# A change to a kernel

A Trainium2 kernel in raw Bass for eight cores. Each change is traced through the code before it is run; then its result is given, and at the end why.

## The inputs

From the reference program:

~~~python
D_MODEL = 1024
BATCH = 8
SEQ = 4096
DEPTH = 4
DEC_BATCH = 8
DEC_SEQ = 64
PAST_LEN = 2048
CHUNK = 64
D_MIX = D_MODEL
D_CONV = D_MIX // 2
D_POOL = D_MIX - D_CONV
CONV_WIDTH = 31
POOL_WINDOWS = (2, 4, 8, 16)
N_POOL_GROUPS = len(POOL_WINDOWS)
POOL_GROUP = D_POOL // N_POOL_GROUPS
MAX_POOL = max(POOL_WINDOWS)
D_FF = 4 * D_MODEL
PLE_DIM = 256
EPS = 1e-6
kernel_name = "hybrid_conv_pool_stream_step"
def setup_inputs(seed: int = 0) -> dict:
    key = jax.random.key(seed)
    ks = jax.random.split(key, 24)
    f32 = jnp.float32
    nrm = lambda k, s, sc: (jax.random.normal(k, s, f32) * sc).astype(f32)
    return {
        "x_prompt": nrm(ks[0], (BATCH, SEQ, D_MODEL), 1.0),
        "x_sample": nrm(ks[1], (DEC_BATCH, DEC_SEQ, D_MODEL), 1.0),
        "p_prompt": nrm(ks[2], (DEPTH, BATCH, SEQ, PLE_DIM), 1.0),
        "p_sample": nrm(ks[3], (DEPTH, DEC_BATCH, DEC_SEQ, PLE_DIM), 1.0),
        "cache_conv": nrm(ks[4], (DEPTH, DEC_BATCH, CONV_WIDTH - 1, D_CONV), 1.0),
        "cache_pool": nrm(ks[5], (DEPTH, DEC_BATCH, MAX_POOL - 1, D_POOL), 1.0),
        "w_in": nrm(ks[6], (DEPTH, D_MODEL, 2 * D_CONV + D_POOL), D_MODEL ** -0.5),
        "conv_w": nrm(ks[7], (DEPTH, CONV_WIDTH, D_CONV), CONV_WIDTH ** -0.5),
        "conv_b": nrm(ks[8], (DEPTH, D_CONV), 0.02),
        "ln_g": 1.0 + nrm(ks[9], (DEPTH, D_CONV), 0.05),
        "ln_b": nrm(ks[10], (DEPTH, D_CONV), 0.02),
        "pool_w": nrm(ks[11], (DEPTH, N_POOL_GROUPS, POOL_GROUP, POOL_GROUP), POOL_GROUP ** -0.5),
        "pool_scale": 1.0 + nrm(ks[12], (DEPTH, D_POOL), 0.05),
        "w_out": nrm(ks[13], (DEPTH, D_MIX, D_MODEL), D_MIX ** -0.5),
        "g_mix": 1.0 + nrm(ks[14], (DEPTH, D_MODEL), 0.05),
        "g_ffn": 1.0 + nrm(ks[15], (DEPTH, D_MODEL), 0.05),
        "g_ple": 1.0 + nrm(ks[16], (DEPTH, D_MODEL), 0.05),
        "w_ff1": nrm(ks[17], (DEPTH, D_MODEL, D_FF), D_MODEL ** -0.5),
        "w_ff2": nrm(ks[18], (DEPTH, D_FF, D_MODEL), D_FF ** -0.5),
        "w_ple": nrm(ks[19], (DEPTH, PLE_DIM, D_MODEL), PLE_DIM ** -0.5),
        "w_gate": nrm(ks[20], (DEPTH, D_MODEL, D_MODEL), D_MODEL ** -0.5),
        "g_final": 1.0 + nrm(ks[21], (D_MODEL,), 0.05),
    }
~~~

## The kernel

This version passes the check below. Parts that the changes do not touch are left out, as marked.

~~~python
import collections
import contextlib
import itertools
import numpy as np
import concourse.bass as bass
import concourse.mybir as mybir
from concourse.bass_utils import run_bass_kernel_spmd
F32 = mybir.dt.float32
BF16 = mybir.dt.bfloat16
ALU = mybir.AluOpType
AF = mybir.ActivationFunctionType
AX = mybir.AxisListType
# ... lines 13 to 16 left out
DEC = 64
DEPTH = 4
# ... lines 19 to 22 left out
T = 512
NTILE = SEQ // T
UW = 2048
POOL_W = (2, 4, 8, 16)
P = 8
N = T // P
NS = DEC // P
NG = 32
CH = 16
# ... lines 32 to 35 left out
C_GMIX, C_GFFN, C_GPLE, C_LG, C_LB, C_PS = 0, 8, 16, 24, 28, 32
# ... lines 37 to 40 left out
NI = NTILE * DEPTH
ITEMS = [(t, l) for l in range(DEPTH) for t in range(NTILE)]
INDEX = {it: i for i, it in enumerate(ITEMS)}
FIRST = [min(i for i in range(NI) if ITEMS[i][1] == l) for l in range(DEPTH)]
LEAVES = [i + 2 >= NI or ITEMS[i + 2][0] != ITEMS[i][0] for i in range(NI)]
OUT_AT = list(itertools.accumulate(int(v) for v in LEAVES))
NF = 5
# ... lines 48 to 53 left out
    for n_ in range(NCV):
        CV_SLOT[32 * (FIRST[l_ - 1] + 1) + n_ * 32 * (FIRST[l_] - FIRST[l_ - 1] - 2) // NCV] = (l_, n_)
class Plan:
    def __init__(self, kind):
        self.kind = kind
# ... lines 59 to 65 stand in the diff
class Steps:
    def __init__(self, sem, names, last=()):
        self.sem = sem
        self.names = tuple(names.split())
        self.last = tuple(last)
        self.count = 0
    def at(self, l, name):
        if name in self.last:
            return len(self.names) * DEPTH + self.last.index(name) + 1
        return len(self.names) * l + self.names.index(name) + 1
    def mark(self, inst, l, name):
        self.count += 1
        assert self.count == self.at(l, name), (name, l, self.count)
        inst.then_inc(self.sem, 1)
def tile_of(i):
    return ITEMS[i][0]
def layer_of(i):
    return ITEMS[i][1]
def plan_of(j):
    if j < 1:
        return Plan("first")
    if layer_of(j - 1) == DEPTH - 1:
        return Plan("result")
    return Plan("fresh" if LEAVES[j - 1] else "normal")
# ... lines 90 to 99 left out
def build_program():
# ... lines 101 to 108 left out
    pp = din("pp", [DEPTH, NTILE, 2, 128, T]); psm = din("psm", [DEPTH, 2, 128, DEC])
    cc = din("cc", [DEPTH, 128, NG * 4]); cpl = din("cpl", [DEPTH, 128, 4 * P * 2])
# ... lines 111 to 113 left out
    yp = dout("yp", [NTILE, KD, 128, T]); ys = dout("ys", [128, KD * DEC])
    ncp = dout("ncp", [DEPTH, 128, 4 * P * 4]); npp = dout("npp", [DEPTH, 128, 4 * P * 2])
    ncs = dout("ncs", [DEPTH, 128, 4 * P * 4]); nps = dout("nps", [DEPTH, 128, 4 * P * 2])
# ... lines 117 to 119 left out
    with contextlib.ExitStack() as st:
        def sb(name, shape, dt):
            return st.enter_context(nc.sbuf_tensor(name, list(shape), dt))
        def sem(name):
            return st.enter_context(nc.semaphore(name))
# ... lines 125 to 127 left out
        ffr = [sb("ffr%d" % i, [128, UW], BF16) for i in range(NF)]
        mxr = [sb("mxr%d" % i, [128, UW], BF16) for i in range(NM)]
        plw = sb("plw", [128, UW], BF16)
        wpl = sb("wpl", [128, 512], BF16)
        smr = [sb("smr%d" % i, [128, SW], BF16) for i in range(2)]
        pt = sb("pt", [128, 2, T], BF16)
        c2 = sb("c2", [128, NG, 4 + N], BF16)
# ... lines 135 to 141 stand in the diff
        sq1 = [sb("sqg%d" % i, [128, T], BF16) for i in range(2)]
        acc0 = sb("acc0", [128, T], F32); acc1 = sb("acc1", [128, T], F32)
        r0 = sb("r0", [128, T], F32)
        tg = [sb("tg%d" % i, [128, T], F32) for i in range(3)]
        mn = sb("mn", [128, N], F32); m2 = sb("m2", [128, N], F32); rs = sb("rs", [128, N], F32)
        tab = sb("tab", [128, NCOL], F32); cbt = sb("cbt", [128, DEPTH * NG], F32)
        ones_d = sb("ones_d", [128, 128], BF16); ones_b = sb("ones_b", [128, 128], BF16)
        epsb = sb("epsb", [128, 1], F32)
        invcnt = sb("invcnt", [128, 4, P, 2], F32); fx = sb("fx", [128, P, 2], F32)
        hist_c = sb("hist_c", [128, DEPTH, NG, 4], BF16)
        hist_u = sb("hist_u", [128, DEPTH, 4, P, 2], F32)
        tail = sb("tail", [128, 4, P, 4], F32)
        xS = sb("xS", [128, KD, DEC], F32); hS = sb("hS", [128, KD, DEC], BF16)
        hidS = sb("hidS", [128, 32, DEC], BF16); sqS = sb("sqS", [128, KD, DEC], BF16)
# ... lines 156 to 166 stand in the diff
        tailS = sb("tailS", [128, 4 * P, 4], F32)
        pS = sb("pS", [128, 2, DEC], BF16)
        hcS = sb("hcS", [128, NG * 4], F32); huS = sb("huS", [128, 4, P, 2], F32); hoS = sb("hoS", [128, 4, P, 2], F32)
        bank = [st.enter_context(nc.psum_tensor("bank%d" % i, [128, 512], F32)) for i in range(8)]
        bkF, bkM, bkT, bkS = bank[0:3], bank[3:6], bank[6], bank[7]
# ... lines 172 to 174 left out
        wff = [sem("wff%d" % i) for i in range(NF)]; wmx = [sem("wmx%d" % i) for i in range(NM)]
        wsm = [sem("wsm%d" % i) for i in range(2)]; wpw = sem("wpw"); wpe = sem("wpe")
        ffl = [[sem("ffl%d%d" % (a, i)) for i in range(NF)] for a in range(2)]
# ... lines 178 to 180 left out
        xl = [[sem("xl%d%d" % (s, i)) for i in range(2)] for s in range(2)]
        ptl = sem("ptl"); cmv = sem("cmv"); xmv = sem("xmv"); yst = [sem("yst%d" % i) for i in range(2)]
        tlo = sem("tlo"); npo = sem("npo")
        pF, pG, pW, pC, pL, pQ, pO = [sem("p" + n) for n in "FGWCLQO"]
# ... lines 185 to 187 left out
        aT, aGl, aU, aHc, aHu, aSc, aSu = [sem("a" + n) for n in ("T", "Gl", "U", "Hc", "Hu", "Sc", "Su")]
        aRl, aLq, aLm, aLr, aSi, aPm, aTl = [sem("a" + n) for n in ("Rl", "Lq", "Lm", "Lr", "Si", "Pm", "Tl")]
        dH = {k: sem("dH" + k) for k in "mfgy"}
        dF, dXG, dXO, dTP, dSq, dC, dTl, dCv = [sem("d" + n) for n in ("F", "XG", "XO", "TP", "Sq", "C", "Tl", "Cv")]
        dL2, dV, dSb, dMu, dPd, dPx = [sem("d" + n) for n in ("L2", "V", "Sb", "Mu", "Pd", "Px")]
        gA = {k: sem("gA" + k) for k in "mfgy"}
        gS1, gW, gMu, gWS = [sem("g" + n) for n in ("S1", "W", "Mu", "WS")]
        sxl, spl, shc, shu, scm, sxm, sst, sso, sys_ = [sem("s_" + n) for n in ("x", "p", "hc", "hu", "cm", "xm", "st", "so", "ys")]
        sPE, sACT, sDVE = sem("sPE"), sem("sACT"), sem("sDVE")
        tp = Steps(sPE, "st_m ln q st_f st_g ple", ("st_y",))
        ta = Steps(sACT, "sq_m ln_m ex_m tg tl hc hu u su lq mn m2 lnl exl si0 si1 si2 si3 sq_f ln_f ex_f r0 r1 r2 r3 "
                         "sq_g ln_g ex_g tt", ("sq_y", "ln_y", "ex_y"))
        td = Steps(sDVE, "t_m h_m c tl cv s1 s2 sc v v2 sb mu d3 d2 d1 d0 pq xo t_f h_f h2_0 h2_1 h2_2 h2_3 xf t_g h_g tp xg",
                   ("t_y", "y"))
        def tcol(l, base, k):
            c = C_GFIN + k if l is None else l * NV + base + k
            return tab[:, c:c + 1]
# ... lines 205 to 213 left out
        def phases(ap, w):
            return ap.rearrange("p (a n) -> p a n", n=w)
# ... lines 216 to 250 left out
        def load_ff(e, n):
            j, f = divmod(n, 32)
            u = (U_F1 if f < 16 else U_F2 - 16) + f
            if n - NF in range(32):
                stored(e, wff, n - NF)
            if j == 1:
                stored(e, wff, f)
            copied(e, j, u)
            src = wall[0, u] if j == 0 else wb[layer_of(j), u]
            e.dma_start(out=ffr[n % NF][:, :], in_=src).then_inc(ffl[FF_AT[n][0]][n % NF], 16)
# ... lines 261 to 269 left out
        def load_sm(e, n):
            i, m = divmod(n, 4)
            l = layer_of(i)
            if n - 2 in range(4):
                stored(e, wsm, n - 2)
            if i == 1:
                stored(e, wsm, m)
            if l and i == FIRST[l]:
                e.wait_ge(cvs[l % 2], 16 * 4 * ((l + 1) // 2))
            e.dma_start(out=smr[n % 2][:, :], in_=swall[0, m] if i == 0 else swb[l, m]).then_inc(sml[SM_AT[n][0]][n % 2], 16)
        def load_wpl(e, i):
            l = layer_of(i)
            if i == 1:
                e.wait_ge(wpw, 16)
            if l and i == FIRST[l]:
                e.wait_ge(cvp[l % 2], 16 * ((l + 1) // 2))
            e.dma_start(out=wpl[:, :], in_=pwall[0] if i == 0 else pwb[l]).then_inc(wpll[ONE_AT[i][0]], 16)
        def load_plw(e, i):
            if i == 1:
                e.wait_ge(wpe, 16)
            copied(e, i, U_P)
            e.dma_start(out=plw[:, :], in_=wall[0, U_P] if i == 0 else wb[layer_of(i), U_P]).then_inc(pll[ONE_AT[i][0]], 16)
# ... lines 292 to 301 left out
        def write_back(e, j, f):
            p = plan_of(j)
            if j == 0:
                u = (U_F1 if f < 16 else U_F2 - 16) + f
                e.wait_ge(ffl[0][f % NF], 16 * FF_AT[f][1])
                e.dma_start(out=wb[0, u], in_=ffr[f % NF][:, :]).then_inc(wff[f % NF], 16)
# ... lines 308 to 321 left out
        def loads(e, j, f, mine):
# ... lines 323 to 332 left out
            if j + 1 < NI and f in p.c:
                n = 4 * (j + 1) + p.c.index(f)
                if n + 2 < 4 * NI and mine((n + 2) // 4):
                    e.wait_ge(pC, n + 1)
# ... lines 337 to 351 left out
        def mixbank_free(e, j, q):
# ... lines 353 to 358 left out
            elif qp < 24:
                e.wait_ge(dC if qp % 2 else aGl, 4 * (jp + 1) + (qp - 16) // 2 + 1)
# ... lines 361 to 376 left out
        def pe(e):
# ... lines 378 to 380 left out
            def stat_s(l, kind):
                e.wait_ge(sACT, ta.at(l, "sq_" + kind))
# ... lines 383 to 385 left out
            def ff1(j, f):
# ... lines 387 to 390 left out
                e.wait_ge(ffl[FF_AT[u][0]][u % NF], 16 * FF_AT[u][1])
                for mm in range(2):
                    o = 2 * f + mm
                    bk = bkF[(40 * j + o) % 3]
# ... lines 395 to 399 left out
                    if ls is not None:
                        if o == 0:
                            e.wait_ge(sDVE, td.at(ls, "h_f"))
                        elif o % 8 == 0:
                            e.wait_ge(sACT, ta.at(ls, "r%d" % (o // 8 - 1)))
# ... lines 405 to 408 left out
            def ff2(j, f):
# ... lines 410 to 413 left out
                bk = bkF[(40 * j + 32 + m) % 3]
                e.wait_ge(ffl[FF_AT[u][0]][u % NF], 16 * FF_AT[u][1])
# ... lines 416 to 431 left out
            def gate(j, m):
# ... lines 433 to 440 left out
                bk = mixbank(j, 2 * m)
# ... lines 442 to 452 left out
                bk = mixbank(j, 2 * m + 1)
                mixbank_free(e, j, 2 * m + 1)
                if m == 0:
                    e.wait_ge(pll[ONE_AT[i][0]], 16 * ONE_AT[i][1])
                    e.wait_ge(ptl, 16 * (i + 1))
# ... lines 458 to 461 left out
            def ple_s(l):
                e.wait_ge(spl, 16 * (l + 1))
                e.wait_ge(sACT, ta.at(l, "tt"))
# ... lines 465 to 469 left out
            def w_in(j, idx):
# ... lines 471 to 478 left out
                bk = mixbank(j, 16 + idx)
                mixbank_free(e, j, 16 + idx)
                for k in range(KD):
                    if idx == 0:
                        e.wait_ge(dH["m"], 8 * i + k + 1)
                    inst = e.matmul(bk[:, 0:T], lhsT=col2(w, k, mm), rhs=h[s][:, k, :], start=k == 0, stop=k == KD - 1)
                if ls is not None:
# ... lines 486 to 489 left out
                    oo = (idx % 2) * 256 + (idx // 2) * DEC if idx < 8 else (idx - 8) * DEC
                    for k in range(KD):
                        inst = e.matmul(bkS[:, oo:oo + DEC], lhsT=col2(w, k, mm), rhs=hS[:, k, :], start=k == 0, stop=k == KD - 1)
                inst.then_inc(pW, 1)
            def conv(j, m):
                i = j + 1
                ls = sample_mix(j)
                n = 4 * i + m
                w = smr[n % 2]
# ... lines 499 to 505 stand in the diff
                    for k in range(NK):
                        c0 = g * NX * CH + P * (NK - 1 - k) * CH
                        inst = e.matmul(bk[:, g * N:(g + 1) * N], lhsT=w[:, c0:c0 + 128], rhs=c2[:, 4 * g + m, k:k + N],
                                        start=k == 0, stop=k == NK - 1)
                if ls is not None:
                    if m == 0:
                        e.wait_ge(scm, 128 * (ls + 1))
                        e.wait_ge(sACT, ta.at(ls, "u"))
                    for g in range(8):
                        for k in range(NK):
                            c0 = g * NX * CH + P * (NK - 1 - k) * CH
                            oo = (4 * g + m) * NS
                            inst = e.matmul(bkS[:, oo:oo + NS], lhsT=w[:, c0:c0 + 128], rhs=c2S[:, 4 * g + m, k:k + NS],
                                            start=k == 0, stop=k == NK - 1)
                inst.then_inc(pC, 1)
            def ln_stat(j):
# ... lines 522 to 524 left out
                for g in range(8):
                    e.matmul(bkT[:, 0:N], lhsT=ones_b[:, :], rhs=sq0[1][:, g * N:(g + 1) * N], start=g == 0, stop=g == 7)
# ... lines 527 to 535 left out
            def pool_mm(j):
# ... lines 537 to 541 left out
                for g in range(4):
                    bk = mixbank(j, 32 + g)
                    mixbank_free(e, j, 32 + g)
                    e.matmul(bk[:, 0:T], lhsT=wpl[:, g * 128:(g + 1) * 128], rhs=h[s][:, 4 + g, :], start=True, stop=True).then_inc(pQ, 1)
# ... lines 546 to 551 left out
            def w_out(j, m):
# ... lines 553 to 560 left out
                bk = mixbank(j, 36 + m)
# ... lines 562 to 568 left out
                if ls is not None:
                    if m == 0:
                        e.wait_ge(sDVE, td.at(ls, "pq"))
                        e.wait_ge(sACT, ta.at(ls, "si3"))
# ... lines 573 to 623 left out
        def act(e):
# ... lines 625 to 630 left out
            def root(kind, n):
                r = r0
                e.wait_ge(pT[kind], n + 1)
                e.activation(out=r[:, :], in_=bkT[:, 0:T], func=AF.Ln, bias=epsb[:, 0:1]).then_inc(aR[kind], 1)
                e.wait_ge(aR[kind], 2 * n + 1)
                e.activation(out=r[:, :], in_=r[:, :], func=AF.Exp, scale=-0.5).then_inc(aR[kind], 1)
            def square_s(l, kind):
                ta.mark(e.activation(out=sqS[:, :, :], in_=xS[:, :, :], func=AF.Square), l, "sq_" + kind)
            def root_s(l, kind):
                e.wait_ge(sPE, tp.at(l, "st_" + kind))
                ta.mark(e.activation(out=rS[:, :], in_=bkS[:, 0:DEC], func=AF.Ln, bias=epsb[:, 0:1]), l, "ln_" + kind)
                e.wait_ge(sACT, ta.at(l, "ln_" + kind))
                ta.mark(e.activation(out=rS[:, :], in_=rS[:, :], func=AF.Exp, scale=-0.5), l, "ex_" + kind)
            def relu(j, f):
                ls = sample_ff(j)
                for o in (2 * f, 2 * f + 1):
                    e.wait_ge(pF, 40 * j + o + 1)
                    e.activation(out=hid[:, o, :], in_=bkF[(40 * j + o) % 3][:, 0:T], func=AF.Relu).then_inc(aRl, 1)
                    if ls is not None and o % 8 == 7:
                        g = o // 8
                        ta.mark(e.activation(out=hidS[:, 8 * g:8 * g + 8, :], in_=phases(bkS[:, 0:512], DEC), func=AF.Relu), ls, "r%d" % g)
            def gate(j, m):
# ... lines 653 to 656 left out
                e.activation(out=tg[m % 3][:, :], in_=mixbank(j, 2 * m)[:, 0:T], func=AF.Tanh, scale=0.5).then_inc(aT, 1)
            def gate_square(j, k):
                i = j - 1
                if layer_of(i) < DEPTH - 1 and LEAVES[i]:
                    return
                e.wait_ge(dXG, 8 * i + k + 1)
                if layer_of(i) == DEPTH - 1:
                    square("y", results(i) - 1, k, ybuf(k))
                elif not LEAVES[i]:
                    square("m", j + 1, k, x[i % 2][:, k, :])
            def glu(j, m):
                i = j + 1
                e.wait_ge(pW, 12 * i + 2 * m + 1)
                if m == 3:
                    e.wait_ge(dC, 4 * i + 1)
                e.activation(out=tg[m % 3][:, :], in_=mixbank(j, 16 + 2 * m)[:, 0:T], func=AF.Tanh, scale=0.5).then_inc(aGl, 1)
# ... lines 673 to 686 stand in the diff
                e.wait_ge(pW, 12 * i + 9 + m)
                e.activation(out=ub[:, m, :, 2:2 + N], in_=phases(mixbank(j, 24 + m)[:, 0:T], N), func=AF.Copy).then_inc(aU, 1)
            def u_save(j):
                i = j + 1
                e.wait_ge(aU, 4 * i + 4)
# ... lines 692 to 699 stand in the diff
                e.activation(out=tail[:, :, :, :], in_=tail[:, :, :, :], func=AF.Copy, scale=0.5).then_inc(aTl, 1)
            def ln_square(j, m):
                i = j + 1
                e.wait_ge(dCv, 4 * i + m + 1)
                e.activation(out=phases((tg[1], tg[2], acc0, r0)[m][:, :], N), in_=conv_out(m), func=AF.Square).then_inc(aLq, 1)
            def ln_root(j):
                i = j + 1
                e.wait_ge(pL, i + 1)
                e.activation(out=mn[:, :], in_=bkT[:, 0:N], func=AF.Copy).then_inc(aLm, 1)
                e.activation(out=m2[:, :], in_=bkT[:, 0:N], func=AF.Square).then_inc(aLm, 1)
# ... lines 710 to 712 left out
                e.activation(out=rs[:, :], in_=rs[:, :], func=AF.Exp, scale=-0.5).then_inc(aLr, 1)
            def ln_root_s(l):
                e.wait_ge(sPE, tp.at(l, "ln"))
                ta.mark(e.activation(out=mnS[:, :], in_=bkS[:, 256:256 + NS], func=AF.Copy), l, "mn")
                ta.mark(e.activation(out=m2S[:, :], in_=bkS[:, 256:256 + NS], func=AF.Square), l, "m2")
                e.wait_ge(sDVE, td.at(l, "v2"))
                ta.mark(e.activation(out=rsS[:, :], in_=m2S[:, :], func=AF.Ln), l, "lnl")
                e.wait_ge(sACT, ta.at(l, "lnl"))
                ta.mark(e.activation(out=rsS[:, :], in_=rsS[:, :], func=AF.Exp, scale=-0.5), l, "exl")
            def silu(j, m):
# ... lines 723 to 737 stand in the diff
                e.activation(out=h[i % 2][:, 4 + g, :], in_=mixbank(j, 32 + g)[:, 0:T], func=AF.Copy,
                             scale=tcol(layer_of(i), C_PS, g)).then_inc(aPm, 1)
            def mix_s(l):
                i = FIRST[l]
                e.wait_ge(pW, 12 * i + 8)
                ta.mark(e.activation(out=tS[:, 0:4, :], in_=phases(bkS[:, 0:256], DEC), func=AF.Tanh, scale=0.5), l, "tg")
# ... lines 744 to 750 stand in the diff
                e.wait_ge(pW, 12 * FIRST[l] + 12)
                ta.mark(e.activation(out=ubS[:, :, :, 2:2 + NS], in_=bkS[:, 0:256].rearrange("p (m a n) -> p m a n", m=4, n=NS),
                                     func=AF.Copy), l, "u")
                e.wait_ge(sACT, ta.at(l, "u"))
                if l:
                    e.wait_ge(sso, 16 * l)
                ta.mark(e.activation(out=hoS[:, :, :, :], in_=ubS[:, :, :, NS:NS + 2], func=AF.Copy), l, "su")
            e.wait_ge(ready, 2)
            e.wait_ge(setup, 32)
            for j in range(-1, NI + 1):
                p = plan_of(j)
                mix = j + 1 < NI
                for f in range(32):
# ... lines 764 to 805 left out
                    if mix:
                        i = j + 1
                        if f in p.xq:
                            for k in [k for k in range(KD) if p.xq[k // 2] == f]:
                                e.wait_ge(xl[i % 2][k // 4], 16 * x_loads(i))
# ... lines 811 to 841 left out
                        if f in p.c:
# ... lines 843 to 845 left out
                            if f == p.c[3] and sample_mix(j) is not None:
                                ls = sample_mix(j)
                                e.wait_ge(sDVE, td.at(ls, "cv"))
                                ta.mark(e.activation(out=lqS[:, :, :], in_=cvS[:, :, :], func=AF.Square), ls, "lq")
                        if f == p.ln:
# ... lines 851 to 858 stand in the diff
                        if f == p.si:
                            for m in range(4):
                                silu(j, m)
                            if sample_mix(j) is not None:
# ... lines 863 to 869 stand in the diff
                                k = 4 * p.o.index(f) + m
                                e.wait_ge(dXO, 8 * i + k + 1)
                                square("f", i, k, x[i % 2][:, k, :])
                        if f == p.sf:
# ... lines 874 to 879 left out
        def dve(e):
            def scale_rows(kind, n, s, l, gbase):
                r = r0
                e.wait_ge(aR[kind], 2 * n + 2)
                for k in range(KD):
                    e.scalar_tensor_tensor(out=ybuf(k) if kind == "y" else h[s][:, k, :], in0=ybuf(k) if kind == "y" else x[s][:, k, :],
                                           scalar=tcol(l, gbase, k), in1=r[:, :], op0=ALU.mult, op1=ALU.mult).then_inc(dH[kind], 1)
            def scale_rows_s(l, kind, gl, gbase):
                e.wait_ge(sACT, ta.at(l, "ex_" + kind))
                td.mark(e.tensor_tensor(out=tS[:, :, :], in0=xS[:, :, :], in1=tcols(gl, gbase, KD, DEC), op=ALU.mult), l, "t_" + kind)
# ... lines 890 to 894 left out
            def hid_square(j, f):
                for o in (2 * f, 2 * f + 1):
                    e.wait_ge(aRl, 32 * j + o + 1)
                    e.tensor_tensor(out=hid[:, o, :], in0=hid[:, o, :], in1=hid[:, o, :], op=ALU.mult).then_inc(dSq, 1)
                if f % 4 == 3 and sample_ff(j) is not None:
                    ls, g = sample_ff(j), f // 4
                    e.wait_ge(sACT, ta.at(ls, "r%d" % g))
                    v = hidS[:, 8 * g:8 * g + 8, :]
                    td.mark(e.tensor_tensor(out=v, in0=v, in1=v, op=ALU.mult), ls, "h2_%d" % g)
            def ff_add(j, m):
                s = j % 2
                e.wait_ge(pF, 40 * j + 33 + m)
                e.tensor_tensor(out=x[s][:, m, :], in0=bkF[(40 * j + 32 + m) % 3][:, 0:T], in1=x[s][:, m, :], op=ALU.add).then_inc(dF, 1)
            def gate(j, m):
                i = j - 1
                s = i % 2
                t = tg[m % 3]
                e.wait_ge(aT, 8 * i + m + 1)
                e.wait_ge(pG, 16 * i + 2 * m + 2)
                e.scalar_tensor_tensor(out=t[:, :], in0=t[:, :], scalar=1.0, in1=mixbank(j, 2 * m + 1)[:, 0:T],
                                       op0=ALU.add, op1=ALU.mult).then_inc(dTP, 1)
                e.wait_ge(dTP, 8 * i + m + 1)
                dst = ybuf(m) if LEAVES[i] else x[s][:, m, :]
                e.scalar_tensor_tensor(out=dst, in0=t[:, :], scalar=0.5, in1=x[s][:, m, :], op0=ALU.mult, op1=ALU.add).then_inc(dXG, 1)
            def glu(j, m):
                i = j + 1
                bk = mixbank(j, 17 + 2 * m)
                if m == 0 and j >= 1 and LEAVES[j - 1]:
                    e.wait_ge(yst[1], 16 * OUT_AT[j - 1])
                e.wait_ge(aGl, 4 * i + m + 1)
                e.wait_ge(pW, 12 * i + 2 * m + 2)
                last = tile_of(i) == NTILE - 1
                if last:
                    l = layer_of(i)
                    if l and m == 0:
# ... lines 930 to 941 stand in the diff
                                               scalar=1.0, in1=phases(bkS[:, 256:512], NS)[:, :, NS - 4:NS], op0=ALU.add, op1=ALU.mult), l, "tl")
            def conv_evict(j, m):
                i = j + 1
                l = layer_of(i)
                if m == 0 and j >= 1 and LEAVES[j - 1]:
                    e.wait_ge(yst[0], 16 * OUT_AT[j - 1])
                e.wait_ge(pC, 4 * i + m + 1)
                bias = cbt[:, l * NG:(l + 1) * NG].rearrange("p (g m) -> p g m", m=4)[:, :, m:m + 1].to_broadcast([128, 8, N])
                e.scalar_tensor_tensor(out=conv_out(m), in0=phases(mixbank(j, 28 + m)[:, 0:T], N), scalar=0.5, in1=bias,
                                       op0=ALU.mult, op1=ALU.add).then_inc(dCv, 1)
            def ln_sum(j, m):
# ... lines 953 to 956 left out
                e.tensor_tensor(out=sq0[0][:, :] if m == 3 else tg[1][:, :], in0=tg[1][:, :],
                                in1=(tg[2], acc0, r0)[m - 1][:, :], op=ALU.add).then_inc(dL2, 1)
            def pool_diff(j, g):
                i = j + 1
                hv = phases(h[i % 2][:, 4 + g, :], N)
# ... lines 962 to 965 left out
                if tile_of(i) == 0:
                    n = 4 * layer_of(i) + GORD.index(g)
                    e.tensor_tensor(out=fx[:, :, :], in0=s[:, :, 2:4], in1=invcnt[:, g, :, :], op=ALU.mult).then_inc(dPx, 1)
# ... lines 969 to 972 left out
                else:
                    e.scalar_tensor_tensor(out=hv, in0=s[:, :, 2:2 + N], scalar=1.0 / POOL_W[g], in1=ub[:, g, :, 2:2 + N],
                                           op0=ALU.mult, op1=ALU.subtract).then_inc(dPd, 1)
# ... lines 976 to 980 left out
            def conv_evict_s(l):
                e.wait_ge(pC, 4 * FIRST[l] + 4)
                bias = cbt[:, l * NG:(l + 1) * NG].rearrange("p (g o) -> p g o", o=1).to_broadcast([128, NG, NS])
                td.mark(e.scalar_tensor_tensor(out=cvS[:, :, :], in0=phases(bkS[:, 0:256], NS), scalar=0.5, in1=bias,
                                               op0=ALU.mult, op1=ALU.add), l, "cv")
                e.wait_ge(sDVE, td.at(l, "cv"))
                td.mark(e.tensor_reduce(out=sfS[:, 0:NS], in_=cvS.rearrange("p g n -> p n g"), axis=AX.X, op=ALU.add), l, "s1")
                e.wait_ge(sACT, ta.at(l, "lq"))
# ... lines 989 to 991 left out
            def ln_apply(j):
# ... lines 993 to 995 left out
                e.tensor_tensor(out=m2[:, :], in0=bkT[:, N:2 * N], in1=m2[:, :], op=ALU.subtract).then_inc(dV, 1)
                e.wait_ge(dV, 2 * i + 1)
                e.tensor_scalar(out=m2[:, :], in0=m2[:, :], scalar1=0.0, scalar2=EPS, op0=ALU.max, op1=ALU.add).then_inc(dV, 1)
# ... lines 999 to 1002 left out
                for m in (2, 3):
                    e.wait_ge(dSb, 4 * i + m + 1)
                    e.tensor_tensor(out=conv_out(m), in0=conv_out(m), in1=over(rs[:, :], 8, N),
                                    op=ALU.mult).then_inc(dMu, 1)
            def ln_apply_s(l):
                e.wait_ge(sACT, ta.at(l, "m2"))
# ... lines 1009 to 1012 left out
                e.wait_ge(sACT, ta.at(l, "exl"))
                e.wait_ge(sDVE, td.at(l, "sb"))
                td.mark(e.tensor_tensor(out=cvS[:, :, :], in0=cvS[:, :, :], in1=over(rsS[:, :], NG, NS), op=ALU.mult), l, "mu")
            def out_add(j, m):
# ... lines 1017 to 1019 left out
                e.tensor_tensor(out=x[s][:, m, :], in0=mixbank(j, 36 + m)[:, 0:T], in1=x[s][:, m, :], op=ALU.add).then_inc(dXO, 1)
# ... lines 1021 to 1025 left out
            for g, w in enumerate(POOL_W):
                for pos in range(w - 1):
                    e.memset(invcnt[:, g, pos % P, pos // P:pos // P + 1], 1.0 / (pos + 1)).then_inc(dset, 1)
            e.memset(hist_c[:, :, :, :], 0.0).then_inc(dset, 1)
# ... lines 1030 to 1104 left out
        def pool(e):
            def add(kind, n, k):
# ... lines 1107 to 1111 left out
                e.tensor_tensor(out=sq[7 % nb][:, :] if k == 7 else acc[:, :], in0=acc[:, :], in1=sq[k % nb][:, :],
                                op=ALU.add).then_inc(gA[kind], 1)
            def windows(g, u, a_, b_, n, base, W, done, free):
# ... lines 1115 to 1118 left out
                def plus(o, i0, i1):
                    e.tensor_tensor(out=o, in0=i0, in1=i1, op=ALU.add).then_inc(done, 1)
# ... lines 1121 to 1151 left out
            def sample_windows(l):
                e.wait_ge(sACT, ta.at(l, "u"))
# ... lines 1154 to 1158 left out
            def ln_add(j, m):
# ... lines 1160 to 1163 left out
                sum_ = phases(tg[0][:, :], N)
                e.tensor_tensor(out=phases(sq0[1][:, :], N) if m == 3 else sum_, in0=conv_out(0) if m == 1 else sum_,
                                in1=conv_out(m), op=ALU.add).then_inc(gS1, 1)
# ... lines 1167 to 1177 left out
            v = ones_b.rearrange("p (a c) -> p a c", c=CH)
            e.wait_ge(gset, 1)
            e.affine_select(out=v, in_=v, compare_op=ALU.is_ge, fill=0.0, base=0, pattern=[[-CH, P], [0, CH]],
                            channel_multiplier=1).then_inc(gset, 1)
            e.wait_ge(gset, 2)
            e.affine_select(out=v, in_=v, compare_op=ALU.is_ge, fill=0.0, base=CH - 1, pattern=[[CH, P], [0, CH]],
# ... lines 1184 to 1208 stand in the diff
                        add("g", j - 1, 7)
                    if 0 <= j < NI and f >= 20 and f % 2 == 0:
                        add("g", j, (f - 18) // 2)
                    if j >= 1:
                        kind, n = ("y", results(j - 1) - 1) if layer_of(j - 1) == DEPTH - 1 else ("m", j + 1)
                        inner = layer_of(j - 1) == DEPTH - 1 or not LEAVES[j - 1]
                        if inner and f == p.g[0]:
                            add(kind, n, 1)
                            add(kind, n, 2)
                        if inner and f == p.g[1]:
                            for k in range(3, 7):
                                add(kind, n, k)
                        if inner and f == p.g[1] + 1:
                            add(kind, n, 7)
                        if f == 8 and j < NI:
                            e.wait_ge(pG, 16 * j)
                            e.dma_start(out=pt[:, :, :], in_=pp[layer_of(j), tile_of(j)].rearrange("k p t -> p k t")).then_inc(ptl, 16)
                            l = sample_gate(j)
                            if l is not None and l + 1 < DEPTH:
                                e.wait_ge(sPE, tp.at(l, "ple"))
                                e.dma_start(out=pS[:, :, :], in_=psm[l + 1].rearrange("k p t -> p k t")).then_inc(spl, 16)
                    if mix:
# ... lines 1231 to 1246 left out
                        if f == p.ln:
                            e.wait_ge(aLr, 2 * i + 2)
                            for m in (0, 1):
                                e.wait_ge(dSb, 4 * i + m + 1)
                                e.tensor_tensor(out=conv_out(m), in0=conv_out(m), in1=over(rs[:, :], 8, N),
                                                op=ALU.mult).then_inc(gMu, 1)
                            if sample_mix(j) is not None:
                                sample_windows(sample_mix(j))
                        if f in p.o:
                            for m in range(4):
                                k = 4 * p.o.index(f) + m
                                if k:
                                    add("f", i, k)
        def sp(e):
            def load_x(i, hh):
                ti, l = ITEMS[i]
                if l:
                    e.wait_ge(yst[hh], 16 * OUT_AT[INDEX[(ti, l - 1)]])
                src = xb if l else xp
                e.dma_start(out=x[i % 2][:, 4 * hh:4 * hh + 4, :],
                            in_=src[ti][4 * hh:4 * hh + 4].rearrange("k p t -> p k t")).then_inc(xl[i % 2][hh], 16)
            def store_x(i, hh):
                dst = yp if layer_of(i) == DEPTH - 1 else xb
                e.dma_start(out=dst[tile_of(i)][4 * hh:4 * hh + 4].rearrange("k p t -> p k t"),
                            in_=(cv, X)[hh][:, :, :]).then_inc(yst[hh], 16)
            for hh in range(2):
                load_x(0, hh)
            e.dma_start(out=tab[:, :], in_=tabd[:, :]).then_inc(setup, 16)
            e.dma_start(out=cbt[:, :], in_=cbd[:, :]).then_inc(setup, 16)
# ... lines 1276 to 1289 stand in the diff
                        e.wait_ge(dXG, 8 * (j - 1) + 4 * hh + 4)
                        if mix:
                            load_x(j + 1, hh)
                        if layer_of(j - 1) < DEPTH - 1:
                            store_x(j - 1, hh)
                    if j >= 1 and layer_of(j - 1) == DEPTH - 1:
                        if f == p.sy + 1:
                            for hh in range(2):
                                e.wait_ge(dH["y"], 8 * (results(j - 1) - 1) + 4 * hh + 4)
                                store_x(j - 1, hh)
                            if sample_gate(j) is not None:
                                e.wait_ge(sDVE, td.at(DEPTH - 1, "y"))
                                e.dma_start(out=ys[:, :], in_=xS.rearrange("p k n -> p (k n)")).then_inc(sys_, 16)
                    if mix:
# ... lines 1304 to 1318 stand in the diff
                                e.wait_ge(aTl, l + 1)
                                e.dma_start(out=ncp[l], in_=tail.rearrange("p m a n -> p (m a n)")).then_inc(tlo, 16)
                        if f == p.c[0]:
                            if ls is not None:
                                e.wait_ge(sACT, ta.at(ls, "su"))
                                e.dma_start(out=nps[ls], in_=hoS.rearrange("p m a n -> p (m a n)")).then_inc(sso, 16)
                                if ls + 1 < DEPTH:
                                    e.dma_start(out=hcS[:, :], in_=cc[ls + 1]).then_inc(shc, 16)
                                    e.dma_start(out=huS.rearrange("p m a n -> p (m a n)"), in_=cpl[ls + 1]).then_inc(shu, 16)
                            if tile_of(i) == NTILE - 1:
# ... lines 1329 to 1338 stand in the diff
            e.wait_ge(sys_, 16)
            e.wait_ge(tlo, 16 * DEPTH)
            e.wait_ge(npo, 16 * DEPTH)
            e.wait_ge(sst, 16 * DEPTH)
# ... lines 1343 to 1349 left out
def lay_tokens(a, n):
    s = a.shape
    t = s[-2] // (P * n)
    a = a.reshape(s[:-2] + (t, n, P, s[-1]))
    k = len(s) - 2
    return a.transpose(tuple(range(k)) + (k, k + 3, k + 2, k + 1)).reshape(s[:-2] + (t, s[-1], P * n))
def inputs(x_prompt, x_sample, p_prompt, p_sample, cache_conv, cache_pool, w_in, conv_w, conv_b,
# ... lines 1357 to 1375 left out
    def cols(w):
        return w.reshape(DEPTH, KD, 128, 256).transpose(0, 2, 1, 3).reshape(DEPTH, 128, UW)
# ... lines 1378 to 1381 left out
    for m in range(8):
        for half in range(2):
            b = w2[:, 2048 * half:2048 * half + 2048, 128 * m:128 * m + 128]
            units.append(b.reshape(DEPTH, 16, 128, 128).transpose(0, 2, 1, 3).reshape(DEPTH, 128, UW))
    units += [cols(wg[:, :, 256 * q:256 * q + 256]) for q in range(4)]
    units.append(wp.reshape(DEPTH, 2, 128, D).transpose(0, 2, 1, 3).reshape(DEPTH, 128, UW))
    wall = np.stack(units, 1)
    shared = {"wall": np.ascontiguousarray(wall), "swall": np.ascontiguousarray(swall), "tabd": tab,
              "cbd": np.ascontiguousarray(np.tile(cbl, (P, 1))),
              "pwall": f(f(pool_w).transpose(0, 2, 1, 3)).reshape(DEPTH, 128, 512)}
    in_maps = []
    for i in range(NCORES):
        m = dict(shared)
        m["xp"] = f(lay_tokens(f(x_prompt[i]), N)).reshape(NTILE, KD, 128, T)
        m["xs"] = f(lay_tokens(f(x_sample[i]), NS).reshape(KD, 128, DEC).transpose(1, 0, 2)).reshape(128, KD * DEC)
        m["pp"] = f(lay_tokens(f(p_prompt[:, i]), N)).reshape(DEPTH, NTILE, 2, 128, T)
# ... lines 1398 to 1404 stand in the diff
        in_maps.append(m)
    return in_maps
def outputs(r):
    def back(a, n):
        t = a.size // (D * P * n)
        return a.reshape(t, D, P, n).transpose(0, 3, 2, 1).reshape(t * P * n, D)
    def hist(a, n, skip):
        return a.reshape(DEPTH, 128, 4, P, n).transpose(0, 4, 3, 2, 1).reshape(DEPTH, P * n, DC)[:, skip:]
    ncore = len(r)
    y_prompt = np.stack([back(r[i]["yp"], N) for i in range(ncore)], 0)
    y_sample = np.stack([back(np.ascontiguousarray(r[i]["ys"].reshape(128, KD, DEC).transpose(1, 0, 2)), NS) for i in range(ncore)], 0)
# ... lines 1416 to 1419 left out
    return tuple(a.astype(np.float32) for a in (y_prompt, y_sample, n_cp, n_pp, n_cs, n_ps))
# ... lines 1421 to 1427 left out
~~~

## The check

Each version is built for the chip and then run in the instruction-level simulator with its race detector on. The run must end, and the outputs must be finite and agree with the reference within bounds. A version can fail by a data race, a semaphore race, a deadlock, NaN or inf, wrong values, a read of memory that it has not written, or a refusal by the build. The simulator fills memory that was never written with NaN and refuses most reads of bytes that still belong to an earlier tile.

## Change 1, to the kernel above

~~~diff
--- before.py
+++ after.py
@@ -59,7 +59,7 @@
         self.sg, self.g, self.sy, self.xq, self.sm = 0, (3, 4), -1, (), 6
         self.w, self.c, self.ln, self.q, self.si, self.o, self.sf = (8, 9, 10), (11, 12, 14, 15), 16, 20, 21, (22, 23), 25
         if kind in ("first", "fresh", "result"):
-            self.xq, self.sm = (6, 7, 7, 8), 9
+            self.xq, self.sm = (5, 6, 7, 8), 9
             self.w, self.c, self.ln, self.q, self.si, self.o, self.sf = (11, 12, 13), (14, 15, 17, 18), 19, 23, 24, (25, 26), 28
         if kind == "result":
             self.sy = 6
@@ -135,7 +135,9 @@
         cv = sb("cv", [128, 4, T], F32)
         cvg = cv.reshape([128, 8, 4, N])
         X = sb("X", [128, 4, T], F32)
-        cb = X.bitcast(BF16).reshape([128, 8, T])
+        cb = X.bitcast(BF16).reshape([128, 8 * T])[:, 0:NG * (4 + N)].rearrange("p (q n) -> p q n", n=4 + N)
+        cbm = cb.rearrange("p (b m) n -> p b m n", m=4)
+        Xa = X.reshape([128, P, 4, N])
         ub = sb("ub", [128, 4, P, 2 + N], F32)
         pa = sb("pa", [128, P, 2 + N], F32); pb = sb("pb", [128, P, 2 + N], F32)
         sq0 = [sb("sqm%d" % i, [128, T], BF16) for i in range(4)]
@@ -156,11 +158,11 @@
         rS = sb("rS", [128, DEC], F32); tS = sb("tS", [128, KD, DEC], F32)
         hfS = hidS.bitcast(F32).reshape([128, 1024])
         cvS = hfS[:, 0:256].rearrange("p (g n) -> p g n", n=NS)
-        XS = hfS[:, 256:512].rearrange("p (m t) -> p m t", t=DEC)
+        XS = hfS[:, 256:512].rearrange("p (a m n) -> p a m n", a=P, n=NS)
         ubS = hfS[:, 512:832].rearrange("p (m a n) -> p m a n", m=4, n=2 + NS)
         c2S = hidS.reshape([128, 2048])[:, 1664:2048].rearrange("p (g n) -> p g n", n=4 + NS)
         lqS = sqS.bitcast(F32).reshape([128, NG, NS])
-        cS = tS.bitcast(BF16).reshape([128, 1024])[:, 512:768].rearrange("p (m a n) -> p m a n", m=4, n=NS)
+        cS = tS.bitcast(BF16).reshape([128, 1024])[:, 512:896].rearrange("p (q n) -> p q n", n=4 + NS)
         paS = sb("paS", [128, P, 2 + NS], F32); pbS = sb("pbS", [128, P, 2 + NS], F32)
         sfS = sb("sfS", [128, 2 * NS], F32); s12S = sb("s12S", [128, 2 * NS], BF16)
         mnS = sb("mnS", [128, NS], F32); m2S = sb("m2S", [128, NS], F32); rsS = sb("rsS", [128, NS], F32)
@@ -499,7 +501,6 @@
                 e.wait_ge(sml[SM_AT[n][0]][n % 2], 16 * SM_AT[n][1])
                 if m == 0:
                     e.wait_ge(cmv, 128 * (i + 1))
-                    e.wait_ge(aHc, i + 1)
                 bk = mixbank(j, 28 + m)
                 mixbank_free(e, j, 28 + m)
                 for g in range(8):
@@ -673,14 +674,15 @@
             def halos(j):
                 i = j + 1
                 l, ti = layer_of(i), tile_of(i)
+                if j >= 1 and LEAVES[j - 1]:
+                    e.wait_ge(yst[1], 16 * OUT_AT[j - 1])
                 if i >= 1:
-                    e.wait_ge(pC, 4 * i)
                     e.wait_ge(pQ, 4 * i)
                 if ti >= 1:
                     pi = INDEX[(ti - 1, l)]
                     e.wait_ge(aSc, pi + 1)
                     e.wait_ge(aSu, pi + 1)
-                e.activation(out=c2[:, :, 0:4], in_=hist_c[:, l, :, :], func=AF.Copy).then_inc(aHc, 1)
+                e.activation(out=cb[:, :, 0:4], in_=hist_c[:, l, :, :], func=AF.Copy).then_inc(aHc, 1)
                 e.activation(out=ub[:, :, :, 0:2], in_=hist_u[:, l, :, :, :], func=AF.Copy).then_inc(aHu, 1)
             def u_evict(j, m):
                 i = j + 1
@@ -692,8 +694,8 @@
                 e.activation(out=hist_u[:, layer_of(i), :, :, :], in_=ub[:, :, :, N:N + 2], func=AF.Copy).then_inc(aSu, 1)
             def c_save(j):
                 i = j + 1
-                e.wait_ge(cmv, 128 * (i + 1))
-                e.activation(out=hist_c[:, layer_of(i), :, :], in_=c2[:, :, N:N + 4], func=AF.Copy).then_inc(aSc, 1)
+                e.wait_ge(dC, 4 * i + 4)
+                e.activation(out=hist_c[:, layer_of(i), :, :], in_=cb[:, :, N:N + 4], func=AF.Copy).then_inc(aSc, 1)
             def tail_scale(j):
                 l = layer_of(j + 1)
                 e.wait_ge(dTl, 4 * l + 4)
@@ -723,15 +725,8 @@
                 i = j + 1
                 l = layer_of(i)
                 e.wait_ge(xmv, 128 * (i + 1))
-                e.activation(out=h[i % 2][:, m, :], in_=X[:, m, :], func=AF.Silu, bias=tcol(l, C_LB, m),
+                e.activation(out=phases(h[i % 2][:, m, :], N), in_=Xa[:, :, m, :], func=AF.Silu, bias=tcol(l, C_LB, m),
                              scale=tcol(l, C_LG, m)).then_inc(aSi, 1)
-            def x_move(j):
-                i = j + 1
-                e.wait_ge(dMu, 2 * i + 2)
-                e.wait_ge(gMu, 2 * i + 2)
-                for a in range(P):
-                    e.dma_start(out=X[:, :, a * N:(a + 1) * N],
-                                in_=cv.reshape([128, 32, N])[CH * a:CH * (a + 1), :, :]).then_inc(xmv, 16)
             def pool_evict(j, g):
                 i = j + 1
                 e.wait_ge(pQ, 4 * i + g + 1)
@@ -744,7 +739,7 @@
                 e.wait_ge(sDVE, td.at(l, "tl"))
                 ta.mark(e.activation(out=tailS[:, :, :], in_=tailS[:, :, :], func=AF.Copy, scale=0.5), l, "tl")
                 e.wait_ge(shc, 16 * (l + 1))
-                ta.mark(e.activation(out=c2S[:, :, 0:4], in_=phases(hcS[:, :], 4), func=AF.Copy, scale=2.0), l, "hc")
+                ta.mark(e.activation(out=cS[:, :, 0:4], in_=phases(hcS[:, :], 4), func=AF.Copy, scale=2.0), l, "hc")
                 e.wait_ge(shu, 16 * (l + 1))
                 ta.mark(e.activation(out=ubS[:, :, :, 0:2], in_=huS[:, :, :, :], func=AF.Copy), l, "hu")
             def u_evict_s(l):
@@ -851,8 +846,6 @@
                             ln_root(j)
                             if sample_mix(j) is not None:
                                 ln_root_s(sample_mix(j))
-                        if f == p.ln + 1:
-                            x_move(j)
                         if f == p.q:
                             for g in range(4):
                                 pool_evict(j, g)
@@ -863,7 +856,7 @@
                                 ls = sample_mix(j)
                                 e.wait_ge(sxm, 128 * (ls + 1))
                                 for m in range(4):
-                                    ta.mark(e.activation(out=hS[:, m, :], in_=XS[:, m, :], func=AF.Silu, bias=tcol(ls, C_LB, m),
+                                    ta.mark(e.activation(out=phases(hS[:, m, :], NS), in_=XS[:, :, m, :], func=AF.Silu, bias=tcol(ls, C_LB, m),
                                                          scale=tcol(ls, C_LG, m)), ls, "si%d" % m)
                         if f in p.o:
                             for m in range(4):
@@ -930,12 +923,12 @@
                         e.wait_ge(tlo, 16 * l)
                     e.scalar_tensor_tensor(out=tail[:, m, :, :], in0=phases(tg[m % 3][:, :], N)[:, :, N - 4:N], scalar=1.0,
                                            in1=phases(bk[:, 0:T], N)[:, :, N - 4:N], op0=ALU.add, op1=ALU.mult).then_inc(dTl, 1)
-                e.scalar_tensor_tensor(out=cb[:, m, :], in0=tg[m % 3][:, :], scalar=1.0, in1=bk[:, 0:T],
+                e.scalar_tensor_tensor(out=cbm[:, :, m, 4:4 + N], in0=phases(tg[m % 3][:, :], N), scalar=1.0, in1=phases(bk[:, 0:T], N),
                                        op0=ALU.add, op1=ALU.mult).then_inc(dC, 1)
             def glu_s(l):
                 e.wait_ge(sACT, ta.at(l, "tg"))
-                td.mark(e.scalar_tensor_tensor(out=cS.rearrange("p m a n -> p (m a n)"), in0=tS[:, 0:4, :].rearrange("p k n -> p (k n)"),
-                                               scalar=1.0, in1=bkS[:, 256:512], op0=ALU.add, op1=ALU.mult), l, "c")
+                td.mark(e.scalar_tensor_tensor(out=cS[:, :, 4:4 + NS], in0=tS[:, 0:4, :].rearrange("p k (a n) -> p (k a) n", n=NS),
+                                               scalar=1.0, in1=phases(bkS[:, 256:512], NS), op0=ALU.add, op1=ALU.mult), l, "c")
                 if l:
                     e.wait_ge(sst, 16 * l)
                 td.mark(e.scalar_tensor_tensor(out=tailS[:, :, :], in0=tS[:, 0:4, :].rearrange("p k (a n) -> p (k a) n", n=NS)[:, :, NS - 4:NS],
@@ -1184,25 +1177,29 @@
                             channel_multiplier=-1).then_inc(gset, 1)
             for n in range(NM):
                 load_mx(e, n)
-            for n in range(2):
-                load_sm(e, n)
-            load_wpl(e, 0)
-            for n in range(NF):
-                load_ff(e, n)
-            load_plw(e, 0)
-            e.dma_start(out=pt[:, :, :], in_=pp[0, 0].rearrange("k p t -> p k t")).then_inc(ptl, 16)
-            e.dma_start(out=pS[:, :, :], in_=psm[0].rearrange("k p t -> p k t")).then_inc(spl, 16)
             for b in (pa, pb, paS, pbS):
                 e.memset(b[:, :, :], 0.0).then_inc(gset, 1)
             e.wait_ge(gset, 3)
             e.memset(tg[0][:, 0:1], 0.0).then_inc(ready, 1)
             e.wait_ge(gset, 7)
+            for hh in range(2):
+                e.wait_ge(xl[0][hh], 16)
+            for n in range(2):
+                load_sm(e, n)
+            load_wpl(e, 0)
             for j in range(-1, NI + 1):
                 p = plan_of(j)
                 mix = j + 1 < NI
                 i = j + 1
                 for f in range(32):
                     loads(e, j, f, lambda n: n < 1)
+                    if j == -1 and f == p.c[3]:
+                        for n in range(NF):
+                            load_ff(e, n)
+                    if j == 0 and f == 2:
+                        load_plw(e, 0)
+                        e.dma_start(out=pt[:, :, :], in_=pp[0, 0].rearrange("k p t -> p k t")).then_inc(ptl, 16)
+                        e.dma_start(out=pS[:, :, :], in_=psm[0].rearrange("k p t -> p k t")).then_inc(spl, 16)
                     if 32 * j + f in CV_SLOT:
                         convert(*CV_SLOT[32 * j + f])
                     if j >= 1 and f == 0:
@@ -1276,14 +1273,15 @@
             e.dma_start(out=xS.rearrange("p k n -> p (k n)"), in_=xs[:, :]).then_inc(sxl, 16)
             e.dma_start(out=hcS[:, :], in_=cc[0]).then_inc(shc, 16)
             e.dma_start(out=huS.rearrange("p m a n -> p (m a n)"), in_=cpl[0]).then_inc(shu, 16)
-            for hh in range(2):
-                load_x(1, hh)
             for j in range(-1, NI + 1):
                 p = plan_of(j)
                 mix = j + 1 < NI
                 i = j + 1
                 for f in range(32):
                     write_back(e, j, f)
+                    if j == -1 and f == p.ln:
+                        for hh in range(2):
+                            load_x(1, hh)
                     loads(e, j, f, lambda n: n >= 1)
                     if j >= 1 and LEAVES[j - 1] and f in p.g:
                         hh = p.g.index(f)
@@ -1304,15 +1302,16 @@
                         l = layer_of(i)
                         ls = sample_mix(j)
                         if f == p.w[1]:
+                            e.wait_ge(aHc, i + 1)
                             e.wait_ge(dC, 4 * i + 4)
                             for b in range(P):
-                                e.dma_start(out=c2[CH * b:CH * (b + 1), :, 4:4 + N],
-                                            in_=cb[:, 0:4, b * N:(b + 1) * N]).then_inc(cmv, 16)
+                                e.dma_start(out=c2[CH * b:CH * (b + 1), :, :], in_=cb[:, 4 * b:4 * b + 4, :]).then_inc(cmv, 16)
                             if ls is not None:
+                                e.wait_ge(sACT, ta.at(ls, "hc"))
                                 e.wait_ge(sDVE, td.at(ls, "c"))
                                 for b in range(P):
-                                    e.dma_start(out=c2S[CH * b:CH * (b + 1), :, 4:4 + NS],
-                                                in_=cS[:, :, b, :]).then_inc(scm, 16)
+                                    e.dma_start(out=c2S[CH * b:CH * (b + 1), :, :],
+                                                in_=cS.rearrange("p (m b) n -> p m b n", b=P)[:, :, b, :]).then_inc(scm, 16)
                                 e.wait_ge(sACT, ta.at(ls, "tl"))
                                 e.dma_start(out=ncs[ls], in_=tailS.rearrange("p m n -> p (m n)")).then_inc(sst, 16)
                             if tile_of(i) == NTILE - 1:
@@ -1329,10 +1328,14 @@
                                 e.wait_ge(aSu, i + 1)
                                 e.dma_start(out=npp[l], in_=hist_u[:, l, :, :, :].rearrange("p m a n -> p (m a n)")).then_inc(npo, 16)
                         if f == p.ln + 1:
+                            e.wait_ge(dMu, 2 * i + 2)
+                            e.wait_ge(gMu, 2 * i + 2)
+                            for a in range(P):
+                                e.dma_start(out=Xa[:, a, :, :], in_=cv[CH * a:CH * (a + 1), :, :]).then_inc(xmv, 16)
                             if ls is not None:
                                 e.wait_ge(sDVE, td.at(ls, "mu"))
                                 for a in range(P):
-                                    e.dma_start(out=XS[:, :, a * NS:(a + 1) * NS],
+                                    e.dma_start(out=XS[:, a, :, :],
                                                 in_=cvS[CH * a:CH * (a + 1), :, :]).then_inc(sxm, 16)
             for hh in range(2):
                 e.wait_ge(yst[hh], 16 * OUT_AT[-1])
@@ -1398,7 +1401,7 @@
         m["psm"] = f(lay_tokens(f(p_sample[:, i]), NS)).reshape(DEPTH, 2, 128, DEC)
         c = np.zeros((DEPTH, 32, DC), np.float32)
         c[:, 2:] = f(cache_conv[:, i])
-        m["cc"] = f(c.reshape(DEPTH, 4, P, 4, CH, 8).transpose(0, 2, 4, 5, 3, 1)).reshape(DEPTH, 128, NG * 4)
+        m["cc"] = f(c.reshape(DEPTH, 4, P, 4, CH, 8).transpose(0, 4, 5, 3, 2, 1)).reshape(DEPTH, 128, NG * 4)
         u = np.zeros((DEPTH, 16, DC), np.float32)
         u[:, 1:] = f(cache_pool[:, i])
         m["cpl"] = f(u.reshape(DEPTH, 2, P, 4, 128).transpose(0, 4, 3, 2, 1)).reshape(DEPTH, 128, 4 * P * 2)
~~~

### Trace

**1. Hunks in order.**
- `xq` for first/fresh/result: (6,7,7,8) to (5,6,7,8).
- `cb` becomes [128,32,68] bf16 in X; `cbm` and `Xa` are new views.
- `XS` becomes (a m n); `cS` becomes [128,32,12] inside tS.
- `conv` loses its `aHc` wait.
- `halos` writes cb instead of c2, drops `pC`, gains `yst[1]`.
- `c_save` reads cb after `dC`.
- `silu` reads Xa; `x_move` leaves ACT for SP.
- Sample `hc` goes to cS; sample silu uses the new XS.
- `glu` and `glu_s` write the new layouts.
- Pool start-up: sm/wpl loads after an `xl` wait, ff loads at j=-1 f=c[3], plw/pt/pS at j=0 f=2.
- SP: `load_x(1)` at j=-1 f=p.ln; c2/c2S DMAs move whole rows after `aHc`/`hc`; X DMA issued here.
- Host: transpose of `cc`.

**2. Do the views fit?** N = 512/8 = 64, so 32·68 = 2176 bf16 out of X's 4096. Xa is 8·4·64 = 2048 fp32, exactly X. NS = 8: cS takes bf16 512..896 of tS's 1024, above `tS[:, 0:4, :]`, which ends at bf16 512. XS keeps floats 256..512. All bounds hold.

**3. Does the c2 DMA keep the element order?** Source `cb[:, 4b:4b+4, :]` is [128,4,68]; destination is [16,32,68]. Row p·4+m equals pp·32+g, so p = 8pp+g//4 and m = g%4, the mapping of the old [128,4,64] to [16,32,64] copy. For glu m=3, b=7 the write is row 31, columns 4..67. Halo columns 0..3 come from `hist_c` in the same row order; `c_save` takes columns 64..67. The values are consistent.

**4. X DMA.** `Xa[:, a]` is [128,4,64] and `cv[16a:16a+16]` is [16,4,512]: 32768 elements each. cv's row order is (g,m,n) through `cvg`, so source offset pp·2048+g·256+m·64+n lands at p = 8pp+g, (m,n). Silu then reads `Xa[:, :, m, :]` [128,8,64] into phases(h). Correct. The inner shapes differ (512 against 64), although both sides are contiguous per partition. The old copies already paired unequal shapes of equal size, but with an equal last dimension. The Trainium skill does not say how the builder balances these; a small risk remains.

**5. Sample path.** New `cc` order (0,4,5,3,2,1) gives partition (CH,8), row (m, phase), then position. cS rows are k·8+a in `glu_s` and `(m b)` in the DMA: they agree. Scale 2.0 is retained. Is tS still being read when `hc` writes it? `mix_s` first waits `pW, 12 * i + 8`, by which time the sample w_in has consumed hS, whose producer read tS; the exact h_m wait is in left-out lines. SP waits `ta.at(ls, "hc")` and `td.at(ls, "c")` before the move. Its following `tl` wait precedes `hc` in ACT order, so no new cycle appears.

**6. Removed `aHc` in conv.** conv waits `cmv, 128 * (i + 1)`, and SP issues those eight DMAs after `aHc, i + 1`. Each adds 16, total 128. That closes the halo read.

**7. Removed `pC, 4 * i` in halos.** It guarded c2 columns 0..3, which SP now writes. SP waits `dC, 4 * i + 4`; DVE made that increment after its earlier `conv_evict`, which waited for all four prior pC values. The old convs are finished.

**8. Who else owns X when halos writes it?** The previous silu read X on the same ACT queue, strict FIFO. Item order is layer-major with eight tiles, so every LEAVES entry is true; for j≥1 the leaving item's half is in X until stored. The added `yst[1], 16 * OUT_AT[j - 1]` orders this, and the output writes into X with it. Could that wait hang ACT? The store is issued at f in p.g for a fresh plan and at sy+1 = 7 for a result plan, after ACT's gates or root y. The call site of `halos` is left out; no printed line puts it before them, and the glu on DVE holds the same wait.

**9. X DMA over cb.** SP does not wait `aSc`. The cb-to-c2 reads finished before conv (cmv), and dMu/gMu follow conv. `c_save` is on ACT; dMu follows aLr, which FIFO ACT posts at f == p.ln. `c_save` is ordered if it stands before that block; its call is left out. Nothing printed contradicts this.

**10. Does SP's new mu wait cycle?** At p.ln+1 SP blocks on dMu and gMu. These need ACT, DVE, Pool and PE work at or before that f, plus cmv already sent by SP at w[1]. The sample `mu` wait already stood there. No printed later SP command is needed for it.

**11. Pool start-up.** First plan: c = (14,15,17,18), ln = 19. Pool waits xl[0] = 16; SP issues both halves before its loop. Then sm 0 and 1 and wpl load. At f=14 and 15 pool waits pC 1 and 2 and loads sm 2 and 3. At f=18 the five ff loads start, used first by `ff1` at j=0. plw and pt at j=0 f=2 serve `gate` with i=j-1, so first at j=1; the next pt load is also at j=1 behind `pG, 16 * j`. pS precedes ple_s. SP's printed j==0 write-back waits `ffl[0]`; pool reaches f=18 without it. The plw write-back is left out. `gset` reaches 7 with three set-up steps plus four memsets, as before.

**12. `load_x(1)`.** Issued at j=-1 f=19; ACT first needs x[1] at j=0 f=5. It fills xl[1] once for item 1, counts unchanged.

**13. Earlier `xq`.** Fresh: x halves are issued at f 3 and 4, squares now wait at 5..8; sm stays 9. Result: m squares k=0,1 now precede root y at f=6 on ACT. Can they overwrite y squares that Pool has not added? Pool does y 3..6 at g[1] and 7 next, ahead of its m adds. The guard inside `square` and the ring used for y are left out; no fault can be stated. The other pairs run at f=6 or later.

**14. Weighing.** The riskiest new access is the halo write into X, closed by the `yst[1]` and `dXO` waits; next is the X DMA over cb, closed through aLr to dMu. Residual risks are the hidden guard for the earlier squares and the hidden call sites. Layouts and counts agree throughout, so the forecast is a pass.

Verdict before the run: it passes the check (chance of passing: 73 in 100).

### Result

The version failed with a data race.

~~~text
RaceCondition: Single-core race (core 0)
WRITE(acc0) without proper synchronization with prior op READ(acc0) which is Pool instruction #1495, but this WRITE is only synchronized with Pool instructions through #1491.
Prior Instruction I-57700 :  PL TensorTensor out=[dt.bfloat16@sqm3_set:[[512, 128], [1, 512]]] in=[dt.float32@acc0_set:[[512, 128], [1, 512]], dt.bfloat16@sqm3_set:[[512, 128], [1, 512]]] op=AluOpType.add  update:S[gAy]++1
Current Instruction I-45607 : ACT Activation out=[dt.float32@acc0_set:[[512, 128], [1, 512]]] in=[dt.float32@x0_set:[[4096, 128], [1, 512]], 0, 1, 0] func=ActivationFunctionType.Square  update:S[aQm]++1
~~~

## Trying a fix

Step 13 asked whether these squares overwrite y squares that Pool has not added, but named no fault. The write is ACT's `Square` of `x0` into `acc0`, raising `aQm`: the "m" square of k=0. The unfinished read, Pool #1495, raises `gAy` and writes `sqm3`: the "y" add of k=7, which closes the sum. ACT is ordered only through #1491, likely the k=3 add that freed `sqm3`. In a result plan `p.g[1] + 1` is 5, and the new `xq[0]` is also 5, so nothing orders the two. Formerly the "m" squares began at 6, where root "y" (`sy` = 6) first waits `pT["y"]`, behind Pool's final sum. The change set this off by giving `xq` = (5, 6, 7, 8) to result too. Result plans need the squares behind root "y"; first and fresh have no root "y", so they keep 5.

~~~diff
--- before.py
+++ after.py
@@ -64,4 +64,5 @@
         if kind == "result":
             self.sy = 6
+            self.xq = (6, 7, 7, 8)
 class Steps:
     def __init__(self, sem, names, last=()):
~~~

In result plans the "m" squares again follow root "y", whose `pT["y"]` wait covers Pool's k=7 read of `acc0`. No count or memory size changes, and `sm` stays 9. The new layouts and sample halo already ran through the earlier layers, judging by the place of the race. What remains is the last layer: the `yst[1]` wait in `halos`, whose call is left out, must stand behind root "y", or ACT deadlocks; the outputs are also still uncompared. A pass is likely. Chance of passing: 87 in 100.

The patched version passed the check.

The pass confirms that (5, 6, 7, 8) in result plans was the fault; no chip ran the patched version. The patch cures it, giving back the earlier squares there and keeping them in first and fresh. That root "y" precedes the squares within f=6, and that its `pT["y"]` wait follows Pool's last sum, rests on left-out lines; the try says so of neither.

## Why change 1 failed

The rule is in the Trainium skill's overview: engines run independently, and unsynchronised access to one memory is a real hazard. Equal f values on two queues order nothing. Before the change the protection was `e.wait_ge(pT[kind], n + 1)` in `root`, which ACT likely met ahead of these squares; the calls are not printed. A chip could lose the y sum (not run).

The trace in hindsight. Step 13 reached the place: "m squares k=0,1 now precede root y at f=6 on ACT". It then wrote that Pool does 7 "ahead of its m adds", which orders Pool against itself and says nothing about ACT's write. It asked only about "y squares", not about the accumulator that the k=0 square starts.

The printed `add` has `in0=acc[:, :]` for every k, up to k=7. The printed allocations name only acc0 and acc1 as accumulators, for the four kinds m, f, g and y, so sharing was to be expected. The wait to look for was the one in `root`, since step 13 had just noted that the squares overtook it.

The step then closed as "no fault can be stated", and step 14 kept it only as a residual risk. The layouts and counts that the other steps checked stayed as they were in the patched version, which passed.

To carry over. When a schedule table moves an instruction earlier on its queue, list the semaphore waits it now overtakes there, and check each buffer it reads or writes, accumulators included, against the other engines' accesses that those waits covered.
